# A change to a kernel

A Trainium2 kernel in raw Bass. Each change is traced through the code before it is run; then its result is given, and at the end why.

## The inputs

From the reference program:

~~~python
D_MODEL = 1024
BATCH = 1
SEQ = 512
DEPTH = 1
DEC_BATCH = 8
DEC_SEQ = 4
PAST_LEN = 4096
PAGE_SIZE = 128
CONF_DIM = D_MODEL // 2
CONF_KW = 31
SSM_DINNER = D_MODEL
SSM_HEADDIM = 64
SSM_HEADS = SSM_DINNER // SSM_HEADDIM
SSM_GROUPS = 2
SSM_DSTATE = 128
SSM_KW = 4
SSM_CHUNK = 128
SSM_CONV_DIM = SSM_DINNER + 2 * SSM_GROUPS * SSM_DSTATE
GMLP_DIM = D_MODEL // 2
GMLP_GROUPS = 4
GMLP_CHUNK = 128
D_FF = 2816
FFN_KW = 3
N_BRANCH = 3
EPS = 1e-6
IN_DIM = 2 * CONF_DIM + SSM_DINNER + SSM_CONV_DIM + SSM_HEADS + 2 * GMLP_DIM
kernel_name = "hybrid_conformer_ssd_gmlp_decoder_step"
~~~

The reference program's inputs, by name, type and shape:

~~~text
x_prompt: float32 [1, 512, 1024]
x_sample: float32 [8, 4, 1024]
state_conv_a: float32 [1, 8, 30, 512]
state_ssm: float32 [1, 8, 16, 64, 128]
state_conv_ssm: float32 [1, 8, 3, 1536]
state_conv_ffn: float32 [1, 8, 2, 2816]
norm1_g: float32 [1, 1024]
w_in: float32 [1, 1024, 4624]
w_gate: float32 [1, 1024, 3072]
b_gate: float32 [1, 3072]
conf_conv_w: float32 [1, 31, 512]
conf_conv_b: float32 [1, 512]
conf_ln_g: float32 [1, 512]
conf_ln_b: float32 [1, 512]
conf_w_out: float32 [1, 512, 1024]
ssm_conv_w: float32 [1, 4, 1536]
ssm_conv_b: float32 [1, 1536]
ssm_dt_bias: float32 [1, 16]
ssm_a_log: float32 [1, 16]
ssm_d: float32 [1, 16]
ssm_norm_g: float32 [1, 1024]
ssm_w_out: float32 [1, 1024, 1024]
gmlp_ln_g: float32 [1, 512]
gmlp_ln_b: float32 [1, 512]
gmlp_w_s: float32 [1, 4, 128, 128]
gmlp_b_s: float32 [1, 4, 128]
gmlp_w_out: float32 [1, 512, 1024]
w_o: float32 [1, 1024, 1024]
norm2_g: float32 [1, 1024]
ffn_w_up: float32 [1, 1024, 5632]
ffn_conv_w: float32 [1, 3, 2816]
ffn_conv_b: float32 [1, 2816]
ffn_w_down: float32 [1, 2816, 1024]
final_norm_g: float32 [1024]
~~~

## The kernel

This version passes the check below. Parts that the changes do not touch are left out, as marked.

~~~python
from contextlib import ExitStack
import numpy as np
import concourse.bass as bass
from concourse import mybir
F32 = mybir.dt.float32
F32R = mybir.dt.float32r
ACT = mybir.ActivationFunctionType
ALU = mybir.AluOpType
P = 128
D, SEQ, NB, TS = 1024, 512, 8, 4
SMP = NB * TS
TOK = SEQ + SMP
HALF = TOK // 2
KD = D // P
CONF, CKW = 512, 31
HEADS, HD, STATE, SKW, XBC = 16, 64, 128, 4, 1536
FF, FKW = 2816, 3
NF = FF // P
FFA = 12
FFB = NF - FFA
CH = 128
NCH = SEQ // CH
EPS = 1e-6
SLOTS = 4
WARM = (24, 2, 3, 8)
SAMPLES_AFTER = (0, 0, 0, 1, 1, 2, 2, 2)
H0_BUFS = 4
# ... lines 28 to 34 stand in the diff
ELEM = KD * P
PHASES = [
    ("A", 2, (8, 8, 8, 8), 1),
    ("VU", 2, (8, 8, 8, 8), 1),
    ("X", 3, (8, 8, 8, 8), 1),
    ("G2", 4, (8, 4, 8, 4), 1),
    ("G0", 4, (8, 4, 8, 4), 1),
    ("Z", 2, (8, 8, 8, 8), 1),
    ("G1", 4, (8, 8, 8, 8), 1),
    ("WO", 2, (8, 8, 8, 8), 1),
    ("U1", 6, (8, 8, 8, 8), 1),
    ("D1", 4, (6, 6, 6, 6), 2),
    ("U2", 5, (8, 8, 8, 8), 1),
    ("D2", 4, (5, 5, 5, 5), 2),
]
class Phase:
    def __init__(self, name, quads, kb, per_block, quad0, pair0):
        self.name, self.quads, self.kb, self.per_block = name, quads, kb, per_block
        self.quad0, self.pair0 = quad0, pair0
        self.pairs_per_quad = 2 // per_block
    def pair(self, i, s):
        if self.per_block == 2:
            return i + self.pair0
        return i * 2 + (self.pair0 + s // 2)
    def acc(self, s):
        return s // 2 if self.per_block == 2 else s % 2
def phases():
    out, q, p = {}, 0, 0
    for name, quads, kb, per_block in PHASES:
        out[name] = Phase(name, quads, kb, per_block, q, p)
        q += quads
        p += quads * (2 // per_block)
    return out
PARAM_BLOCKS = [("norm1_g", KD), ("b_gate", 3 * KD), ("conf_w", 4 * CKW), ("conf_b", 4), ("conf_ln_g", 4),
                ("conf_ln_b", 4), ("ssm_w", 12 * SKW), ("ssm_b", 12), ("ssm_g", KD), ("ssm_d", KD),
                ("gmlp_ln_g", 4), ("gmlp_ln_b", 4), ("norm2_g", KD), ("ffn_w", NF * FKW), ("ffn_b", NF),
                ("final_g", KD)]
PARAM_AT, _n = {}, 0
for _name, _k in PARAM_BLOCKS:
    PARAM_AT[_name] = _n
    _n += _k
N_PARAM = _n
def line(k):
    return k - 1 + SEQ + NB * (k - 1 + TS)
def loop(e, lo, hi, body):
    if hi - lo == 1:
        body(lo)
    elif hi > lo:
        with e.Fori(lo, hi) as i:
            body(i)
# ... lines 85 to 94 left out
def build(nc, ins, outs):
    ph = phases()
    order = [x[0] for x in PHASES]
    with ExitStack() as ctx:
        def sb(name, shape, dt=F32):
            return ctx.enter_context(nc.sbuf_tensor(name, shape, dt))
        sems = {}
        def sem(name):
            if name not in sems:
                sems[name] = ctx.enter_context(nc.semaphore(name))
            return sems[name]
# ... lines 106 to 113 left out
        mixed = sb("mixed", [P, KD, TOK])
        ca = sb("ca", [P, 4, TOK])
        temps = sb("temps", [P, 6, 576])
# ... lines 117 to 131 left out
        with ExitStack() as early:
            part0, part1, part2 = (early.enter_context(nc.sbuf_tensor(f"part{n}", [P, 8 * TOK], F32))
                                   for n in range(3))
        branch = sb("branch", [P, 24, TOK], F32R)
# ... lines 136 to 148 left out
        v_sb = mixed[:, 0:4]
        (line_a,) = carve(part1, (P, 4, line(CKW)))
        vnat, ws_t, bs, ws_s = carve(part2, (P, 5, CONF), (P, 4, CH), (P, 4, CH), (SMP, 4, SMP))
        (h_chunk,) = carve(part0, (P, NCH, D))
# ... lines 153 to 158 left out
        z_s = vnat[:, 0].rearrange("p (a n) -> p a n", n=SMP)[:, 0:KD]
# ... lines 160 to 168 left out
        def T(r, n=TOK):
            return temps[:, r, 0:n]
        dt_rows = temps[0:HEADS, 5, 0:TOK]
# ... lines 172 to 174 left out
        misc = ctx.enter_context(nc.psum_tensor("misc", [P, 4, 512], F32))
# ... lines 176 to 225 left out
        def split_hi(act, p, i, s):
            n = p.kb[s] * P
            act.wait_ge(w_landed[s], i * 16 + (p.quad0 + 1) * 16)
            act.activation(w_split[:, s, 0, 0:n], w_raw[:, s, 0:n], ACT.Copy).then_inc(w_hi[s], 1)
# ... lines 230 to 324 left out
        def _(sp):
# ... lines 326 to 331 left out
            for j in range(4):
                sp.dma_start(samples(line_a[:, j], CKW - 1 + SEQ, CKW)[:, :, 0:CKW - 1],
# ... lines 334 to 353 left out
            for j in range(4):
                sp.dma_start(outs["conv_a_p"][:, j], line_a[:, j, SEQ:SEQ + CKW - 1]).then_inc(sem("stored_a"), 16)
                sp.dma_start(outs["conv_a_s"][:, j], samples(line_a[:, j], CKW - 1 + SEQ, CKW)[:, :, TS:])\
# ... lines 357 to 402 left out
        def _(pool):
# ... lines 404 to 415 left out
            def history(hist, f, par, k, conv, taps, done):
                wait(pool, conv, f * taps - taps)
                pool.tensor_copy(samples(temps[:, par], k - 1 + SEQ, k)[:, :, 0:k - 1], pick(hist, f)).then_inc(done, 1)
            def tails(tail, f, par, k, done):
                n = k - 1
                dst = pick(tail, f)
                pool.tensor_copy(dst[:, 0:n], temps[:, par, SEQ:SEQ + n]).then_inc(done, 1)
                pool.tensor_copy(dst[:, n:].rearrange("p (b t) -> p b t", b=NB),
                                 samples(temps[:, par], n + SEQ, k)[:, :, TS:]).then_inc(done, 1)
            pool.memset(eps[:, :], EPS).then_inc(sem("eps_set"), 1)
            pool.memset(temps[0:64, 5, 0:TOK], 0.0).then_inc(sem("rows_zero"), 1)
            pool.memset(line_a[:, :, 0:CKW - 1], 0.0).then_inc(sem("zeros_a"), 1)
# ... lines 428 to 438 left out
            pool.memset(temps[:, 0:2, 0:SKW - 1], 0.0).then_inc(sem("zeros_x"), 1)
            def merge(name, n0):
                p = ph[name]
                def work(i, r):
# ... lines 443 to 447 left out
                    pool.tensor_tensor(pick(mixed, j), pick(mixed, j), T(2), ALU.add).then_inc(sem("merged"), 1)
# ... lines 449 to 469 left out
            pool.memset(temps[:, 0:2, 0:FKW - 1], 0.0).then_inc(sem("zeros_f"), 1)
# ... lines 471 to 486 left out
        def _(act):
            def hi_blocks(name, n, src, dst):
                for j in range(n):
                    act.wait_ge(sem(name + "_f32"), j + 1)
                    act.activation(dst(j), src(j), ACT.Copy).then_inc(sem(name + "_hi"), 1)
# ... lines 492 to 507 left out
            hi_blocks("n1", KD, norm_block, lambda j: h_split[:, j, 0])
            split_hi(act, ph["A"], 0, 2)
            split_hi(act, ph["A"], 0, 3)
            def evac_a(i, s):
                if s % 2 == 0:
                    wait(act, acc_free[1], 2 * i + s // 2 - 1)
                    act.activation(halves(T(s // 2)), acc(0), ACT.Sigmoid).then_inc(acc_free[0], 1)
            act_phase(act, "A", evac_a, unroll=True)
            def evac_vu(i, s):
                a = s % 2
                act.activation(halves((v_sb if i == 0 else u_sb)[:, s]), acc(a), ACT.Gelu_apprx_tanh)\
                    .then_inc(acc_free[a], 1)
            act_phase(act, "VU", evac_vu, unroll=True)
            def to_line(a, r, k):
                for n, (src, dst) in enumerate(zip(acc_pieces(a), line_pieces(temps[:, r], k))):
                    ins_ = act.activation(dst, src, ACT.Copy)
                ins_.then_inc(acc_free[a], 1)
            def silu_x(j):
                cv = temps[:, 2 + j % 2]
                act.wait_ge(sem("x_conv"), (SKW - 1) * (j + 1))
                act.activation(xbc[:, j, 0:SEQ], cv[:, 0:SEQ], ACT.Silu, bias=param("ssm_b", j))
                act.activation(xbc[:, j, SEQ:TOK].rearrange("p (b t) -> p b t", b=NB),
                               conv_pieces(cv, SKW)[2], ACT.Silu, bias=param("ssm_b", j)).then_inc(sem("xbc_done"), 1)
            def evac_x(i, s):
                b = 4 * i + s
                wait(act, sem("x_conv"), (SKW - 1) * (b - 1))
                if b < 2:
                    act.wait_ge(acc_free[1], 4)
                act.activation(tail_x[:, b].rearrange("p (g t) -> p g t", g=NB + 1), acc_tails(s % 2, SKW), ACT.Copy)\
                    .then_inc(sem("tail_x"), 1)
                act.activation(samples(temps[:, s % 2], SKW - 1 + SEQ, SKW)[:, :, 0:SKW - 1], hist_x[:, b], ACT.Copy)
                to_line(s % 2, s % 2, SKW)
                act.wait_ge(acc_free[s % 2], ph["X"].pair(i, s) + 1)
                if b < 2:
                    act.wait_ge(sem("zeros_x"), 1)
                n = line(SKW) - SKW + 1
                act.activation(T(2 + s % 2, n), temps[:, s % 2, 0:n], ACT.Copy, scale=param("ssm_w", b * SKW))\
                    .then_inc(sem("x_first"), 1)
            def beside_x(i, s):
                b = 4 * i + s
                if b >= 1:
                    silu_x(b - 1)
                if b == 1:
                    root("gl", CONF)
                if b == 2:
                    act.wait_ge(sem("dt_sum"), 1)
                    act.activation(dt_rows[:, 0:SEQ], misc[0:HEADS, 2], ACT.Copy)
                    act.activation(dt_rows[:, SEQ:TOK], misc[0:HEADS, 1, 0:SMP], ACT.Copy).then_inc(sem("dt_rows"), 1)
                if b == 5:
                    act.wait_ge(sem("dt_abs"), 1)
# ... lines 558 to 569 stand in the diff
            def gmlp_hi(g):
                act.wait_ge(sem("gm_f32"), g + 1)
                act.activation(branch[:, gmlp_at(g)[0]], u_sb[:, g], ACT.Copy).then_inc(sem("gm_hi"), 1)
            act.wait_ge(sem("hist_landed"), 32)
            act_phase(act, "X", evac_x, unroll=True, between=beside_x)
            silu_x(11)
            def evac_branch(name, g, n0):
                def evac(i, s):
                    j = i * 2 + s // 2
                    if s % 2 == 0:
                        if g == 2:
                            wait(act, acc_free[1], ph["G2"].pair0 + j - 1 if j >= 2 else 0)
                        else:
                            wait(act, sem("merged"), j + (n0 - 1))
                        act.activation(halves(T(s // 2)), acc(0), ACT.Sigmoid,
                                       bias=param("b_gate", i * 2 + (8 * g + s // 2))).then_inc(acc_free[0], 1)
                    elif g != 2:
                        wait(act, sem("merged"), j + n0)
                        act.activation(halves(T(2)), acc(1), ACT.Copy).then_inc(acc_free[1], 1)
                return evac
            def beside_g2(i, s):
                if (i, s) == (0, 2):
                    act.wait_ge(sem("to_end_arg"), 2)
                    act.activation(small[:, TO_END], small[:, TO_END], ACT.Exp).then_inc(sem("dec_exp"), 1)
                    act.activation(small[:, DECAY, 0:NCH * HEADS], small[:, TOTAL, 0:NCH * HEADS], ACT.Exp)\
                        .then_inc(sem("dec_exp"), 1)
                if (i, s) == (0, 2):
                    act.wait_ge(sem("a_turned"), 1)
                    act.activation(a_split[0:HEADS, 0:SEQ], misc[0:HEADS, 2], ACT.Copy)
                    act.activation(a_split[0:HEADS, SEQ:TOK], misc[0:HEADS, 3, 256:256 + SMP], ACT.Copy)\
                        .then_inc(sem("a_hi"), 1)
                if (i, s) == (2, 0):
                    root("cf", CONF)
                if (i, s) in ((2, 2), (2, 3)):
                    for j in (2 * s - 4, 2 * s - 3):
                        act.wait_ge(sem("cf_scaled"), j + 1)
                        act.wait_ge(sem("stored_a"), 16 * 8)
                        act.activation(ca[:, j], ca[:, j], ACT.Silu, bias=param("conf_ln_b", j))\
                            .then_inc(sem("cf_f32"), 1)
                        act.wait_ge(sem("cf_f32"), j + 1)
                        act.activation(branch[:, conf_at(j)[0]], ca[:, j], ACT.Copy).then_inc(sem("cf_hi"), 1)
                if i == 3:
                    act.wait_ge(sem("cf_lo"), 4)
                    act.wait_ge(sem("xb_turned"), s + 1)
                    act.activation(bnat[:, s], misc[:, 2, 0:2 * STATE], ACT.Copy).then_inc(sem("bnat"), 1)
            act.wait_ge(sem("xbc_done"), 12)
            p = ph["G2"]
            ev = evac_branch("G2", 2, 0)
            for i in range(p.quads):
                act_quad(act, p, i, (p, i + 1) if i + 1 < p.quads else after(p), ev, beside_g2)
# ... lines 620 to 636 left out
            def beside_z(i, s):
                if (i, s) == (0, 1):
                    act.wait_ge(sem("xb_turned"), NCH + 1)
                    act.activation(b_stack[0:32], misc[0:SMP, 2, 0:2 * STATE], ACT.Copy)
                    act.activation(b_stack[32:64], misc[0:SMP, 2, 0:2 * STATE], ACT.Copy).then_inc(sem("bnat"), 1)
                if (i, s) == (0, 2):
                    act.wait_ge(sem("s_diff"), 1)
                    act.activation(temps[0:SMP, 4, 0:512], temps[0:SMP, 4, 0:512], ACT.Exp).then_inc(sem("s_exp"), 1)
                    act.activation(T(5, 512), misc[:, 0], ACT.Exp).then_inc(sem("s_exp"), 1)
                    act.wait_ge(sem("xw"), NCH + 1)
                    act.activation(xw_stack[0:32], xw_s, ACT.Copy)
                    act.activation(xw_stack[64:96], xw_s, ACT.Copy).then_inc(sem("xw_hi"), 1)
# ... lines 649 to 656 left out
            def merged_hi(blocks):
                for j in blocks:
                    act.wait_ge(sem("merged"), 9 + j)
                    act.activation(branch[:, mixed_at(j)[0]], mixed[:, j], ACT.Copy).then_inc(sem("mx_hi"), 1)
# ... lines 661 to 667 left out
            def up(name, f0):
                p = ph[name]
                def quad(i, ahead):
                    for r in range(2):
# ... lines 672 to 684 left out
                        act.activation(pick(branch, i * 2 + r), T(4 + r), ACT.Copy).then_inc(sem("f_hi"), 1)
# ... lines 686 to 699 left out
        def _(pe):
            def channel_sum(src, done):
                for half in range(2):
                    mm = pe.matmul(misc[:, half, 0:HALF], ones, src[:, tokens(half)], start=True, stop=True)
                mm.then_inc(done, 1)
            groups = [(h * HALF + o, n) for h in range(2) for o, n in ((0, P), (P, P), (HALF - P, HALF - 2 * P))]
            def token_sum(src):
                for c, (t0, _) in enumerate(groups):
                    mm = pe.matmul(misc[:, 3, c:c + 1], src[:, t0:t0 + P], ones[:, 0:1], start=True, stop=True)
                mm.then_inc(sem("rms_sum"), 1)
            def keep_warm(n):
                for _ in range(n):
                    pe.matmul(misc[:, 2, 0:P], ones, ident, start=True, stop=True)
            def spread_rms(name):
                pe.wait_ge(sem("rms_inverse"), nth(name))
                for c, (t0, n) in enumerate(groups):
                    at = t0 % HALF + P - n
                    mm = pe.matmul(misc[:, c // 3, at:at + n], rms[:, 1, c:c + 1].to_broadcast([P, P]),
                                   ident[:, P - n:P], start=True, stop=True)
                mm.then_inc(sem("rms_spread"), 1)
            def lo_ready(name, slots=(0,)):
                def ready(s, k):
                    if s == slots[0]:
                        pe.wait_ge(sem(name + ("_lo", "_lo_odd")[k % 2]), k // 2 + 1)
                return ready
            def in_order(name, slots):
                def ready(s, k):
                    if s in slots:
                        pe.wait_ge(sem(name), k + 1 + slots[s])
                return ready
            pe.wait_ge(sem("consts_landed"), 16)
            keep_warm(WARM[0])
            pe.wait_ge(sem("n1_added"), KD - 1)
            token_sum(T(2))
            keep_warm(WARM[1])
            spread_rms("n1")
            keep_warm(WARM[2])
            p = ph["A"]
            pe_quad(pe, p, 0, h_rhs, lo_ready("n1"))
            pe_quad(pe, p, 1, h_rhs)
            def turn_dt():
                pe.wait_ge(sem("dt_rows"), 1)
                for c in range(NCH):
                    pe.transpose(misc[:, 2, c * HEADS:(c + 1) * HEADS], dt_rows[:, c * CH:(c + 1) * CH],
                                 ident[0:HEADS, 0:HEADS])
                pe.transpose(misc[0:SMP, 2, NCH * HEADS:(NCH + 1) * HEADS], dt_rows[:, SEQ:TOK],
                             ident[0:HEADS, 0:HEADS]).then_inc(sem("dt_raw"), 1)
            def turn_vn():
                pe.wait_ge(sem("vn_done"), 4)
                for c in range(NCH):
                    if c == 2:
                        pe.wait_ge(sem("dt_read"), 1)
# ... lines 752 to 757 stand in the diff
                mm.then_inc(sem("v_turned"), 1)
            def mix_tokens(pieces):
                pe.wait_ge(sem("vnat"), NCH + 1)
                pe.wait_ge(sem("ws_masked"), 2)
                for g in pieces:
                    b0 = 2 * (g % 2)
                    if g >= 2:
                        pe.wait_ge(sem("mix_read"), g - 1)
                    for c in range(NCH):
                        pe.matmul(misc[:, b0, c * CH:(c + 1) * CH], vnat[:, c, g * P:(g + 1) * P], ws_t[:, g],
                                  start=True, stop=True)
                    pe.matmul(misc[:, b0 + 1, 0:SMP], vnat[0:SMP, NCH, g * P:(g + 1) * P], ws_s[:, g],
                              start=True, stop=True).then_inc(sem("mix"), 1)
            n4 = NCH * HEADS
            def cumulate():
                pe.wait_ge(sem("adt"), 1)
                pe.wait_ge(sem("mix_read"), 4)
                pe.matmul(misc[:, 3, 0:n4], tri, small[:, ADT, 0:n4], start=True, stop=True)
                pe.matmul(misc[0:SMP, 3, n4:n4 + HEADS], mask_s[:, 0], small[0:SMP, ADT, n4:n4 + HEADS],
                          start=True, stop=True)
                pe.matmul(misc[:, 3, 80:80 + n4], ones, small[:, ADT, 0:n4], start=True, stop=True)
                pe.matmul(misc[0:SMP, 3, 80 + n4:160], mask_s[:, 1], small[0:SMP, ADT, n4:n4 + HEADS],
                          start=True, stop=True).then_inc(sem("cum"), 1)
            def turn_rows():
                pe.wait_ge(sem("to_end_arg"), 2)
                for c in range(NCH):
                    pe.transpose(misc[0:HEADS, 2, c * CH:(c + 1) * CH], small[:, A_CUM, c * HEADS:(c + 1) * HEADS],
                                 ident)
                pe.transpose(misc[0:HEADS, 3, 256:256 + SMP], small[0:SMP, A_CUM, n4:n4 + HEADS],
                             ident[0:SMP, 0:SMP]).then_inc(sem("a_turned"), 1)
            def turn_xb(c):
                if c == 0:
                    pe.wait_ge(sem("cf_scaled"), 4)
                    pe.wait_ge(sem("a_rows"), 1)
                elif c < NCH:
                    pe.wait_ge(sem("xdt"), 2 * c)
                    pe.wait_ge(sem("bnat"), c)
                rows, cols = (P, slice(c * CH, (c + 1) * CH)) if c < NCH else (SMP, slice(SEQ, TOK))
                for j in range(KD):
                    pe.transpose(misc[0:rows, j // 4, (j % 4) * P:(j % 4 + 1) * P], xbc[:, j, cols], ident)
                for g in range(2):
                    mm = pe.transpose(misc[0:rows, 2, g * P:(g + 1) * P], xbc[:, 8 + g, cols], ident)
                mm.then_inc(sem("xb_turned"), 1)
            def chunk_sum(c):
                if c == 0:
                    pe.wait_ge(sem("xdt"), 2 * NCH)
                    pe.wait_ge(sem("bnat"), NCH)
                pe.wait_ge(sem("xw"), c + 1)
                for g in range(2):
# ... lines 807 to 819 left out
            def spread(h):
                if h == 0:
                    pe.wait_ge(sem("cbm"), 2)
                if h >= 2:
                    pe.wait_ge(sem("a_exp"), h - 1)
                pe.matmul(misc[:, h % 2], head_of[0:48, h:h + 1].to_broadcast([48, P]), a_split[0:48, 0:SEQ],
                          start=True, stop=True).then_inc(sem("a_spread"), 1)
            def y_head(h):
                b0, rows = 2 + (h // 2) % 2, slice((h % 2) * HD, (h % 2 + 1) * HD)
                if h == 0:
                    pe.wait_ge(sem("chunk_state"), 2 * NCH)
                if h % 2 == 0 and h >= 4:
                    pe.wait_ge(sem("y_sum"), h // 2 - 1)
                pe.wait_ge(sem("mix_head"), h + 1)
                pe.wait_ge(sem("c_decayed"), h + 1)
                for c in range(NCH):
                    cols = slice(c * CH, (c + 1) * CH)
                    mm = pe.matmul(misc[rows, b0, cols], xdt[:, c, h * HD:(h + 1) * HD], T(4 + h % 2, SEQ)[:, cols],
                                   start=True, stop=(c == 0))
                    if c:
                        mm = pe.matmul(misc[rows, b0, cols], h_chunk[:, c - 1, h * HD:(h + 1) * HD],
                                       c_dec[:, h % 2, cols], start=False, stop=True)
                mm.then_inc(sem("y_head"), 1)
            def project_dt():
                pe.wait_ge(sem("dt_w"), 1)
                for k in range(KD):
                    for n, (wp, xp) in enumerate(((0, 0), (0, 1), (1, 0))):
                        for bank, cols in ((2, slice(0, SEQ)), (1, slice(SEQ, TOK))):
                            mm = pe.matmul(misc[0:HEADS, bank, 0:cols.stop - cols.start], w_dt_split[:, wp, k],
                                           h_split[:, k, xp, cols],
                                           start=(k == 0 and n == 0), stop=(k == KD - 1 and n == 2))
                mm.then_inc(sem("dt_sum"), 1)
            def beside_u(s):
                if s == 1:
                    pe.wait_ge(sem("gl_sum"), 1)
                    channel_sum(T(4), sem("gl_mean"))
            pe_quad(pe, ph["VU"], 0, h_rhs)
            pe_quad(pe, ph["VU"], 1, h_rhs, between=beside_u)
            def beside_x(i):
                def between(s):
                    if (i, s) == (0, 0):
                        pe.wait_ge(sem("gl_sq"), 1)
                        token_sum(T(4))
                    if (i, s) == (0, 1):
                        project_dt()
                    if (i, s) == (0, 3):
                        pe.wait_ge(sem("dt_rows"), 1)
                        spread_rms("gl")
                    if (i, s) == (1, 0):
# ... lines 869 to 874 stand in the diff
                        cumulate()
                return between
            for i in range(ph["X"].quads):
                pe_quad(pe, ph["X"], i, h_rhs, between=beside_x(i))
            def beside_g2(i):
                def between(s):
                    if (i, s) == (0, 1):
                        turn_rows()
                    if (i, s) == (1, 2):
                        pe.wait_ge(sem("cf_sum"), 1)
                        channel_sum(T(4), sem("cf_mean"))
                    if (i, s) == (2, 0):
                        pe.wait_ge(sem("a_rows"), 1)
                        pe.wait_ge(sem("cf_sq"), 1)
                        token_sum(T(4))
                    if (i, s) == (2, 1):
                        spread_rms("cf")
                    if i == 3:
                        turn_xb(s)
                return between
            p = ph["G2"]
            rhs = merge_rhs(gmlp_at)
            for i in range(p.quads):
                pe_quad(pe, p, i, rhs, in_order("gm_lo", {1: 0}) if i == 0 else None, beside_g2(i))
            heads = head_groups()
            def beside_g0(i):
                def between(s):
                    if i == 0:
                        chunk_sum(s)
                    if (i, s) == (1, 0):
                        cb_products()
                    k = 4 * i + s
                    for h in heads[k - 1] if k else ():
                        y_head(h)
                    for h in heads[k]:
                        spread(h)
                return between
            p = ph["G0"]
            rhs = merge_rhs(conf_at)
            for i in range(p.quads):
                pe_quad(pe, p, i, rhs, in_order("cf_lo", {1: 0}) if i == 0 else None, beside_g0(i))
            def turn_samples():
                pe.wait_ge(sem("a_exp"), HEADS)
                pe.wait_ge(sem("y_sum"), 8)
                turn_xb(NCH)
                for g in range(2):
                    mm = pe.matmul(misc[0:SMP, 3, g * SMP:(g + 1) * SMP], xbc[:, 8 + g, SEQ:TOK],
                                   xbc[:, 10 + g, SEQ:TOK], start=True, stop=True)
                mm.then_inc(sem("cb"), 1)
# ... lines 924 to 929 left out
            def y_new_tokens():
                pe.wait_ge(sem("s_mix"), 1)
                pe.wait_ge(sem("b_masked"), 1)
                for h in range(HEADS):
                    rows = slice((h % 2) * HD, (h % 2 + 1) * HD)
                    mm = pe.matmul(misc[rows, 2, 256 + (h // 2) * SMP:256 + (h // 2 + 1) * SMP], xdt_s[:, h * HD:(h + 1) * HD],
                                   temps[0:SMP, 4, h * SMP:(h + 1) * SMP], start=True, stop=True)
# ... lines 937 to 999 left out
        def _(dve):
# ... lines 1001 to 1003 left out
                ins_.then_inc(sem("dve_chain"), 1)
                dve.wait_ge(sem("dve_chain"), chained[0])
# ... lines 1006 to 1018 left out
                dve.reciprocal(rms[:, 1], rms[:, 0]).then_inc(sem("rms_inverse"), 1)
            def rstd(name):
                inverse(name)
                dve.wait_ge(sem("rms_spread"), nth(name))
            dve.wait_ge(sem("rows_zero"), 1)
            link(dve.tensor_copy(a_split[:, :], temps[0:64, 5, 0:TOK]))
            for j in range(1, KD):
                dve.wait_ge(sem("n1_sq"), j + 1)
                if j >= 2:
                    dve.wait_ge(sem("n1_added"), j - 1)
                dve.tensor_tensor(T(2), T(0) if j == 1 else T(2), T(j % 2), ALU.add).then_inc(sem("n1_added"), 1)
            rstd("n1")
            dve.wait_ge(sem("params_landed"), 16)
            def scaled(name):
                return lambda j: dve.scalar_tensor_tensor(out=halves(norm_block(j)), in0=halves(xbc[:, j]),
                                                          scalar=param(name, j), in1=stat, op0=ALU.mult, op1=ALU.mult)
            operand("n1", KD, scaled("norm1_g"), norm_block, h_parts)
            dve.wait_ge(sem("small_landed"), 16 * 6)
            dve.tensor_copy(head_of[:, :], heads_f32[:, :])
            link(dve.tensor_copy(w_dt_split[:, 0], w_dt[:, :, :]))
            dve.tensor_tensor(w_dt_split[:, 1], w_dt[:, :, :], w_dt_split[:, 0].bitcast(F32), ALU.subtract)\
                .then_inc(sem("dt_w"), 1)
            def lo(name, i, s):
                split_lo(dve, ph[name], i, s)
            order_next = {"A": ("VU", 0), "VU": ("X", 0), "X": ("G2", 0)}
            def lo_ahead(name, i, s):
                if i + 1 < ph[name].quads:
                    lo(name, i + 1, s)
                else:
                    lo(*order_next[name], s)
            next_tap = [0, 0, 0, 0]
            tap_at = [0, 0, 0, 0]
            last = [None]
            ready = [0]
            def conf_taps(n):
                for _ in range(n):
                    open_ = [b for b in range(ready[0]) if next_tap[b] < CKW]
                    if not open_:
                        return
                    b = min(open_, key=lambda b: (b == last[0], b // 2, next_tap[b]))
                    t, last[0] = next_tap[b], b
                    next_tap[b] += 1
                    w = param("conf_w", b * CKW + t)
                    src, dst = line_a[:, b, t:t + SEQ], ca[:, b, 0:SEQ]
                    if t == 0:
                        ins_ = dve.tensor_scalar(dst, src, w, param("conf_b", b), ALU.mult, ALU.add)
                    else:
                        dve.wait_ge(sem("dve_chain"), tap_at[b])
                        ins_ = dve.scalar_tensor_tensor(out=dst, in0=src, scalar=w, in1=dst,
                                                        op0=ALU.mult, op1=ALU.add)
# ... lines 1069 to 1075 stand in the diff
                w = params[:, PARAM_AT["conf_w"] + b * CKW:PARAM_AT["conf_w"] + (b + 1) * CKW]
                for t in range(TS):
                    ins_ = dve.tensor_tensor(products[:, :, t], ln[:, :, t:t + CKW],
                                             w.unsqueeze(1).to_broadcast([P, NB, CKW]), ALU.mult)
                link(ins_)
                new = ca[:, b, SEQ:TOK]
                link(dve.tensor_reduce(new.rearrange("p (b t) -> p b t", b=NB), products, mybir.AxisListType.X,
                                       ALU.add))
                chained[0] += 1
                dve.tensor_scalar(new, new, param("conf_b", b), None, ALU.add).then_inc(sem("dve_chain"), 1)
            dve.wait_ge(sem("zeros_a"), 1)
            dve.wait_ge(sem("hist_a_landed"), 64)
            for b in range(4):
                lo_ahead("A", b // 2, 2 * (b % 2))
                conf_taps(TAPS_A[0])
                dve.wait_ge(acc_full[1], b + 1)
                dve.wait_ge(acc_free[0], b + 1)
                for src, sig, dst in zip(acc_pieces(1), [T(b % 2)[:, 0:HALF], T(b % 2)[:, HALF:SEQ],
                                                         T(b % 2)[:, SEQ:].rearrange("p (b t) -> p b t", b=NB)],
                                         line_pieces(line_a[:, b], CKW)):
                    ins_ = dve.tensor_tensor(dst, src, sig, ALU.mult)
                ins_.then_inc(acc_free[1], 1)
                dve.wait_ge(acc_free[1], b + 1)
                ready[0] = b + 1
                lo_ahead("A", b // 2, 2 * (b % 2) + 1)
                conf_taps(TAPS_A[1])
            for s in range(SLOTS):
                lo_ahead("VU", 0, s)
                conf_taps(TAPS_V)
            def mask_mixes():
                dve.wait_ge(sem("gmlp_landed"), 16 * GMLP_LOADS)
                dve.tensor_tensor(ws_t, ws_t, tri.unsqueeze(1).to_broadcast([P, 4, CH]), ALU.mult)\
                    .then_inc(sem("ws_masked"), 1)
                dve.tensor_tensor(ws_s, ws_s, mask_s[:, 0].unsqueeze(1).to_broadcast([SMP, 4, SMP]), ALU.mult)\
                    .then_inc(sem("ws_masked"), 1)
            def x_conv(f):
                par, n = f % 2, line(SKW) - SKW + 1
                dve.wait_ge(sem("x_first"), f + 1)
                cv = T(2 + par, n)
                for t in range(1, SKW):
                    src, w = temps[:, par, t:t + n], param("ssm_w", f * SKW + t)
                    if t > 1:
                        conf_taps(1)
                        dve.wait_ge(sem("x_conv"), f * (SKW - 1) + t - 1)
                    dve.scalar_tensor_tensor(out=cv, in0=src, scalar=w, in1=cv, op0=ALU.mult, op1=ALU.add)\
                        .then_inc(sem("x_conv"), 1)
                lo_ahead("X", f // 4, f % 4)
            def four_sum(src, done):
                link(dve.tensor_tensor(T(4), src[:, 0], src[:, 1], ALU.add))
# ... lines 1125 to 1151 left out
                dve.memset(small[:, X_DT], 0.0).then_inc(sem("dve_chain"), 1)
                dve.wait_ge(sem("dve_chain"), chained[0])
# ... lines 1154 to 1180 left out
                                         op0=ALU.mult, op1=ALU.mult).then_inc(sem("adt"), 1)
            def gmlp_lo(g):
                dve.wait_ge(sem("gm_hi"), g + 1)
                dve.tensor_tensor(branch[:, gmlp_at(g)[1]], u_sb[:, g], branch[:, gmlp_at(g)[0]].bitcast(F32),
                                  ALU.subtract).then_inc(sem("gm_lo"), 1)
            def gmlp_mixed(g):
                b0 = 2 * (g % 2)
                dve.wait_ge(sem("mix"), g + 1)
                wait(dve, sem("gm_f32"), g)
                dve.tensor_tensor(T(4, SEQ).rearrange("p (c t) -> p c t", c=NCH),
                                  misc[:, b0].rearrange("p (c t) -> p c t", c=NCH),
                                  bs[:, g].unsqueeze(1).to_broadcast([P, NCH, CH]), ALU.add)
                dve.tensor_tensor(temps[:, 4, SEQ:TOK].rearrange("p (b t) -> p b t", b=NB),
                                  misc[:, b0 + 1, 0:SMP].rearrange("p (b t) -> p b t", b=NB),
                                  bs[:, g, 0:TS].unsqueeze(1).to_broadcast([P, NB, TS]), ALU.add)\
                    .then_inc(sem("mix_read"), 1)
                dve.wait_ge(sem("mix_read"), g + 1)
                dve.tensor_tensor(u_sb[:, g], u_sb[:, g], T(4), ALU.mult).then_inc(sem("gm_f32"), 1)
            def read_sums():
                dve.wait_ge(sem("cum"), 1)
                dve.tensor_copy(small[:, A_CUM, 0:n4], misc[:, 3, 0:n4])
                dve.tensor_copy(small[0:SMP, A_CUM, n4:], misc[0:SMP, 3, n4:n4 + HEADS])
                dve.tensor_copy(small[:, TOTAL, 0:n4], misc[:, 3, 80:80 + n4])
                link(dve.tensor_copy(small[0:SMP, TOTAL, n4:], misc[0:SMP, 3, 80 + n4:160]))
                chained[0] += 1
                dve.memset(small[:, TO_END, n4:], 0.0).then_inc(sem("dve_chain"), 1)
                dve.tensor_tensor(small[:, TO_END, 0:n4], small[:, TOTAL, 0:n4], small[:, A_CUM, 0:n4], ALU.subtract)\
                    .then_inc(sem("to_end_arg"), 1)
                dve.wait_ge(sem("dve_chain"), chained[0])
                dve.tensor_tensor(small[0:SMP, TO_END, n4:], small[0:SMP, TOTAL, n4:], small[0:SMP, A_CUM, n4:],
                                  ALU.subtract).then_inc(sem("to_end_arg"), 1)
            def split_rows():
                dve.wait_ge(sem("a_hi"), 1)
                dve.tensor_tensor(a_split[32:48, 0:SEQ], misc[0:HEADS, 2], a_split[0:HEADS, 0:SEQ].bitcast(F32),
                                  ALU.subtract)
                dve.tensor_tensor(a_split[32:48, SEQ:TOK], misc[0:HEADS, 3, 256:256 + SMP],
                                  a_split[0:HEADS, SEQ:TOK].bitcast(F32),
                                  ALU.subtract).then_inc(sem("a_rows"), 1)
            for s in range(SLOTS):
                lo_ahead("VU", 1, s)
                conf_taps(TAPS_U[s])
                if s == 0:
                    dve.wait_ge(acc_free[0], 6)
                    dve.wait_ge(acc_free[1], 6)
                    four_sum(v_sb, sem("gl_sum"))
                if s == 2:
                    center(v_sb, "gl")
            for f in range(12):
                x_conv(f)
# ... lines 1230 to 1238 stand in the diff
                    scale(v_sb, "gl", "gmlp_ln_g", sem("vn_scaled"))
                    dve.wait_ge(sem("vn_scaled"), 4)
                    for j in range(4):
                        dve.tensor_scalar(v_sb[:, j], v_sb[:, j], param("gmlp_ln_b", j), None, ALU.add)\
                            .then_inc(sem("vn_done"), 1)
# ... lines 1244 to 1256 stand in the diff
            def merge_first(j):
                p = ph["G2"]
                dve.wait_ge(acc_free[0], p.pair0 + j + 1)
                dve.wait_ge(acc_full[1], p.pair0 + j + 1)
                if j == 0:
                    dve.wait_ge(sem("v_turned"), NCH + 1)
                    dve.wait_ge(sem("stored_v"), 16)
                dve.tensor_tensor(halves(mixed[:, j]), acc(1), halves(T(j % 2)), ALU.mult).then_inc(acc_free[1], 1)
            def g2_slot(i, s):
                if s % 2:
                    merge_first(2 * i + s // 2)
                if i + 1 < ph["G2"].quads:
                    lo("G2", i + 1, s)
            read_sums()
            for i in range(2):
                for s in range(SLOTS):
                    g2_slot(i, s)
                    if (i, s) == (0, 3):
                        split_rows()
                    if (i, s) == (1, 1):
                        conf_taps(4 * CKW)
                        dve.wait_ge(sem("dve_chain"), chained[0])
                        four_sum(ca, sem("cf_sum"))
                    elif (i, s) == (1, 3):
                        center(ca, "cf")
                    else:
                        conf_taps(TAPS_G2)
            g2_slot(2, 0)
            inverse("cf")
            g2_slot(2, 1)
            scale(ca, "cf", "conf_ln_g", sem("cf_scaled"))
            g2_slot(2, 2)
            dve.wait_ge(sem("stored_a"), 16 * 8)
            def conf_lo(j):
                dve.wait_ge(sem("cf_hi"), j + 1)
                dve.tensor_tensor(branch[:, conf_at(j)[1]], ca[:, j], branch[:, conf_at(j)[0]].bitcast(F32),
                                  ALU.subtract).then_inc(sem("cf_lo"), 1)
            conf_lo(0)
            conf_lo(1)
            g2_slot(2, 3)
            conf_lo(2)
            conf_lo(3)
            def x_times_dt(c):
                rows = P if c < NCH else SMP
                dve.wait_ge(sem("xb_turned"), c + 1)
                for r in range(2):
                    dst = (xdt[:, c] if c < NCH else xdt_s)[:, r * 512:(r + 1) * 512]
                    dve.tensor_tensor(dst.rearrange("p (h d) -> p h d", h=8),
                                      misc[0:rows, r].rearrange("p (h d) -> p h d", h=8),
# ... lines 1306 to 1375 left out
            def y_times_z(b):
# ... lines 1377 to 1379 left out
                dve.tensor_copy(z_s[:, b], temps[:, b % 2, SEQ:TOK]).then_inc(sem("yz"), 1)
# ... lines 1381 to 1388 left out
            def sample_decays():
                mixs = temps[0:SMP, 4, 0:512]
# ... lines 1391 to 1440 left out
            for r in range(2):
                rows = slice(r * HD, (r + 1) * HD)
                ins_ = dve.tensor_tensor(ys[rows].rearrange("p (j i) -> p j i", j=KD),
                                         misc[rows, 2, 0:KD * SMP].rearrange("p (j i) -> p j i", j=KD),
                                         temps[rows, 5, 0:512].rearrange("p (j r i) -> p j r i", j=KD, r=2)[:, :, r],
# ... lines 1446 to 1456 left out
            for n in (4, 2, 1):
                dst = ys[:, 0:n * SMP] if n > 1 else temps[:, 2, SEQ:TOK]
# ... lines 1459 to 1474 left out
            for j in range(KD):
                dve.wait_ge(sem("mx_hi"), j + 1)
                dve.tensor_tensor(branch[:, mixed_at(j)[1]], mixed[:, j], branch[:, mixed_at(j)[0]].bitcast(F32),
# ... lines 1478 to 1489 left out
            def up(name, f0):
                p = ph[name]
                def quad(i):
                    for r in range(2):
# ... lines 1494 to 1498 left out
                        for t in range(FKW):
                            src, w = temps[:, r, t:t + n_out], param("ffn_w", i * (2 * FKW) + ((f0 + r) * FKW + t))
# ... lines 1501 to 1509 left out
                        for src, sil, dst in zip(acc_pieces(1), conv_pieces(temps[:, 2 + r], FKW),
# ... lines 1511 to 1544 left out
def kernel(**inputs):
# ... lines 1546 to 1598 left out
    shapes = {
        "y": (P, KD, TOK), "conv_a_p": (P, 4, CKW - 1), "conv_a_s": (P, 4, NB, CKW - 1),
# ... lines 1601 to 1625 left out
~~~

## The check

Each version is built for the chip and then run in the instruction-level simulator with its race detector on. The run must end, and the outputs must be finite and agree with the reference within bounds. A version can fail by a data race, a semaphore race, a deadlock, NaN or inf, wrong values, a read of memory that it has not written, or a refusal by the build. The simulator fills memory that was never written with NaN and refuses most reads of bytes that still belong to an earlier tile.

## Change 1, to the kernel above

~~~diff
--- before.py
+++ after.py
@@ -28,7 +28,7 @@
 TAPS_A = (7, 7)
 TAPS_V = 6
 TAPS_U = (3, 7, 0, 2)
-TAPS_X = (4, 4, 4, 4, 2, 3, 2, 4, 4, 2, 2, 4)
+TAPS_X = (5, 4, 5, 2, 3, 1, 3, 3, 2, 2, 1, 1)
 TAPS_G2 = 3
 GMLP_LOADS = 2 + NB
 HEADS_AFTER = (0, 0, 0, 0, 0, 1, 1, 2, 1, 2, 1, 2, 2, 1, 2, 1)
@@ -558,12 +558,12 @@
                     act.activation(small[:, EXPN], small[:, ABS], ACT.Exp, scale=-1.0).then_inc(sem("dt_exp"), 1)
                     act.activation(bias_rows[:, 1], bias_rows[:, 1], ACT.Exp).then_inc(sem("dt_exp"), 1)
                 if b == 6:
-                    for c in range(NCH + 1):
+                    for c in range(NCH):
                         act.wait_ge(sem("v_turned"), c + 1)
-                        if c < NCH:
-                            act.activation(vnat[:, c], misc[:, c], ACT.Copy).then_inc(sem("vnat"), 1)
-                        else:
-                            act.activation(vnat[0:SMP, c], misc[0:SMP, 0], ACT.Copy).then_inc(sem("vnat"), 1)
+                        act.activation(vnat[:, c], misc[:, c], ACT.Copy).then_inc(sem("vnat"), 1)
+                if b == 7:
+                    act.wait_ge(sem("v_turned"), NCH + 1)
+                    act.activation(vnat[0:SMP, NCH], misc[0:SMP, 0], ACT.Copy).then_inc(sem("vnat"), 1)
                 if b >= 10:
                     gmlp_hi(2 * (b - 10))
                     gmlp_hi(2 * (b - 10) + 1)
@@ -752,6 +752,7 @@
                     for j in range(4):
                         mm = pe.transpose(misc[:, c, j * P:(j + 1) * P], v_sb[:, j, c * CH:(c + 1) * CH], ident)
                     mm.then_inc(sem("v_turned"), 1)
+            def turn_vn_samples():
                 pe.wait_ge(sem("vnat"), 1)
                 for j in range(4):
                     mm = pe.transpose(misc[0:SMP, 0, j * P:(j + 1) * P], v_sb[:, j, SEQ:TOK], ident)
@@ -869,6 +870,8 @@
                         turn_dt()
                     if (i, s) == (1, 2):
                         turn_vn()
+                    if (i, s) == (1, 3):
+                        turn_vn_samples()
                     if i == 2 and s < 2:
                         mix_tokens((0, 1) if s == 0 else (2, 3))
                     if (i, s) == (2, 3):
@@ -1069,7 +1072,7 @@
                     chained[0] += 1
                     tap_at[b] = chained[0]
                     ins_.then_inc(sem("dve_chain"), 1)
-            products = temps[:, 4:6].rearrange("p r n -> p (r n)")[:, 0:SMP * CKW]\
+            products = mixed[:, 4:6].rearrange("p r n -> p (r n)")[:, 0:SMP * CKW]\
                 .rearrange("p (b t k) -> p b t k", b=NB, t=TS)
             def conf_samples(b):
                 ln = samples(line_a[:, b], CKW - 1 + SEQ, CKW)
@@ -1230,9 +1233,8 @@
                 conf_taps(TAPS_X[f])
                 if f == 2:
                     inverse("gl")
-                if f in (7, 8):
-                    conf_samples(2 * f - 14)
-                    conf_samples(2 * f - 13)
+                if f in (5, 9, 10, 11):
+                    conf_samples(max(f - 8, 0))
                 if f == 3:
                     mask_mixes()
                 if f == 4:
@@ -1244,13 +1246,14 @@
                     dt_read()
                 if f == 6:
                     softplus()
-                if f == 9:
+                if f == 8:
                     gmlp_mixed(0)
                     gmlp_mixed(1)
+                if f == 9:
+                    gmlp_mixed(2)
+                    gmlp_mixed(3)
                 if f == 10:
-                    gmlp_mixed(2)
                     gmlp_lo(0)
-                    gmlp_mixed(3)
                     gmlp_lo(1)
             gmlp_lo(2)
             gmlp_lo(3)
~~~

### Trace

1. Hunks in order.
 - `TAPS_X` gets new per-f tap counts on the Vector queue (`ca`, `line_a`, `dve_chain`).
 - ACT `beside_x`: the fifth vnat copy (misc bank 0, rows 0:32) moves from b == 6 to b == 7.
 - PE: `turn_vn` is cut in two. The sample transposes into misc bank 0 become `turn_vn_samples`.
 - PE `beside_x`: `turn_vn_samples()` is called at (1, 3).
 - `products` moves from temps rows 4:6 to `mixed[:, 4:6]`.
 - `conf_samples` moves from f = 7, 8 to f = 5, 9, 10, 11.
 - `gmlp_mixed(0/1)` moves from f = 9 to 8, and `(2/3)` from 10 to 9. `gmlp_lo(0/1)` stays at 10.

2. Do the taps still reach 4 × 31 = 124?
 - A: `TAPS_A[0]` at b = 0 finds `ready[0] == 0`, so the first entry yields 3 × 7 = 21 and the second 4 × 7 = 28, giving 49.
 - V adds 24, giving 73. U adds 3+7+0+2 = 12, giving 85.
 - X adds 2 per f inside `x_conv` plus `TAPS_X[f]`: 92, 98, 105, 109, 114, 117, 122, then 124 in f = 7.
 - The old counts gave 91, 97, 103, 109, 113, 118, 122, 124, also ending in f = 7. Any remainder would meet `conf_taps(4 * CKW)` before `four_sum(ca...)`.
 - Each tap with t > 0 waits on `tap_at[b]`, so a changed choice of b still sees its accumulator landed. The counts are sound.

3. Sample indices: `conf_samples(max(f - 8, 0))` gives 5→0, 9→1, 10→2, 11→3. Each b occurs once. All four `line_a` blocks are ready since phase A, and the history was awaited with `hist_a_landed` 64. Output goes to `ca[:, b, SEQ:TOK]`, while taps touch `ca[:, b, 0:SEQ]`, so they are disjoint. The last increments are covered by `dve.wait_ge(sem("dve_chain"), chained[0])` before `four_sum(ca, ...)`.

4. Shape of `products`: `mixed[:, 4:6]` is 2 × 544 = 1088 contiguous elements, and 32 × 31 = 992 are taken. The row merge is legal because whole rows are taken. Operands are fp32 SBUF at the same partitions as before. The Trainium skill's PSUM page does not come into it.

5. Is anything live in `mixed` blocks 4 and 5 from f = 5 to f = 11?
 - `v_sb = mixed[:, 0:4]` stops at block 3; `scale`, the bias add and the transposes use only that part.
 - `merge_first(j)` writes blocks 4 and 5 only from `g2_slot(2, ...)`, later on the same Vector queue and after `link` on each reduce's input writers and later chain waits.
 - `merge` and `merged_hi` come later still.
 - The allocation of `u_sb` is left out. It is written in VU quad 1 and read in `gmlp_mixed`, so an alias there would corrupt it. No printed line places it in `mixed`. The same gap holds for `norm_block`, whose n1 reads end with the n1 operand split before this. The printed code shows no conflict.

6. Reuse of `products` between calls: the four multiplies end in `link(ins_)`, the reduce is itself linked, and the bias add does not read products. For b = 1 the first multiply follows a completed reduce. The Vector page's warning about an unfenced read after write is met by these chain waits.

7. Does a later `conf_samples` read overwritten `line_a` bytes? `line_a` lies in part1, which `branch` overlays. The conf hi copies wait for `cf_scaled` and `stored_a`, the former after f = 11. The gmlp copies start at b = 10, and `gmlp_at` is defined out of sight. In part2 they would hit vnat. Part0 holds `h_chunk`, first used in G0. Taking part0, part1 is untouched. Stores to `conv_a` only read `line_a`.

8. Bank 0 and `v_turned`.
 - PE at (1, 2) transposes c = 0..3 into banks 0..3, giving `v_turned` 1..4. ACT at b = 6 copies them, giving `vnat` 1..4.
 - PE at (1, 3) waits `vnat` ≥ 1, the ACT read of bank 0, then writes bank 0 and increments to 5.
 - ACT at b = 7 waits `NCH + 1` = 5, then makes `vnat` 5.
 - ACT may be reading banks 1..3 while PE writes bank 0, which are separate banks, so no collision under the PSUM rule. Ordinary slot matmuls go to the accumulators.

9. Can ACT at b = 7 and PE at (1, 3) block each other? The slot (1, 3) matmuls need accumulator 1 freed by evac b = 5, and quad 1 weights split during quad 0. `turn_vn` needs `vn_done` (f = 4) and `dt_read` (f = 5), and f = 5 needs `x_first` 6 from evac b = 5. None of these needs ACT b = 7. The chain runs forward.

10. `gmlp_mixed(0)` at f = 8: `x_conv(8)` waits `x_first` 9, from PE slot (2, 0). `mix_tokens((0, 1))` in the same between position waits `vnat` 5 and `ws_masked` 2 (f = 3), neither from Vector f ≥ 8. It has no `mix_read` wait for g < 2. Bank 0 was read by the b = 7 copy under `vnat` 5. Vector therefore receives `mix` 1 and 2.

11. `gmlp_mixed(2)` at f = 9: PE at (2, 1) waits `mix_read` 1 for g = 2 and 2 for g = 3, both from f = 8. Could placing it before `x_first` 10 matter? Whether the between call precedes or follows the slot's matmuls, Vector f = 8 depends only on slot (2, 0). `mix` 3 and 4 then arrive. The old placement at f = 9 for g = 0 was the tighter one.

12. ACT `gmlp_hi(0), (1)` at b = 10 need `gm_f32` 2, from f = 8; at b = 11 they need 4, from f = 9. Vector `gmlp_lo(0)` at f = 10 needs `gm_hi` 1. ACT b = 10 needs `x_conv` of f = 9 only, so no cycle. `gmlp_lo(2), (3)` follow the loop as before. `cumulate` at (2, 3) waits `mix_read` 4, now earlier.

13. Temps row 4: `gmlp_mixed(0)` at f = 8 writes T(4). The earlier reader is PE `token_sum(T(4))` at (0, 0), whose result passed through the "gl" inverse at f = 2. Row 5 (`dt_rows`), written by ACT at b = 2 and read by `turn_dt`, is no longer touched by products. `softplus` at f = 6 works from `small`, with its hidden parts unchanged.

14. Weighing. No count, bank, or chain fails in the printed lines. The riskiest new access is the write of `products` into `mixed[:, 4:6]`. It is closed by `v_sb = mixed[:, 0:4]` and by the chain waits before `merge_first(4)`. The residual doubt is the unseen home of `u_sb`. The forecast is a pass.

Verdict before the run: it passes the check (chance of passing: 86 in 100).

### Result

The version passed the check.

## Why change 1 passed

A near version failed with a data race:

~~~text
RaceCondition: Single-core race (core 0)
WRITE(branch) without proper synchronization with prior op READ(part0) which is DVE instruction #279, but this WRITE is only synchronized with DVE instructions through #273.
Prior Instruction I-8563 : DVE TensorReduce wait:S[dve_chain]>=155 out=[dt.float32@ca_set+1056:[[2176, 128], [1, 32]]] in=[dt.float32@part0_set:[[4352, 128], [31, 32], [1, 31]]] op=AluOpType.add axis=AxisListType.X  update:S[dve_chain]++1
Current Instruction I-1418 : ACT Activation wait:S[gm_f32]>=1 out=[dt.float32r@branch_set:[[13056, 128], [1, 544]]] in=[dt.float32@u_sb_set:[[2176, 128], [1, 544]], 0, 1, 0] func=ActivationFunctionType.Copy  update:S[gm_hi]++1
~~~

From that version to this one:

~~~diff
--- before.py
+++ after.py
@@ -1073,5 +1073,5 @@
                     tap_at[b] = chained[0]
                     ins_.then_inc(sem("dve_chain"), 1)
-            products = part0[:, 0:SMP * CKW]\
+            products = mixed[:, 4:6].rearrange("p r n -> p (r n)")[:, 0:SMP * CKW]\
                 .rearrange("p (b t k) -> p b t k", b=NB, t=TS)
             def conf_samples(b):
~~~

The place most easily broken is the scratch for `conf_samples`. `gmlp_mixed(0)` now runs at f = 8 and raises `gm_f32` to 1, while samples 1, 2 and 3 are computed at f = 9, 10 and 11. ACT's `gmlp_hi(0)` waits only for that count and then writes `branch`, which is allocated after the `early` stack that held `part0`, `part1` and `part2` has closed.

The near version kept `products` in `part0`. Its message names a DVE TensorReduce reading `part0_set` (#279) and an ACT Activation writing `branch_set` under `wait:S[gm_f32]>=1`, synchronized only through DVE #273. The output `ca_set+1056` equals 544 + 512, so the reduce is sample block b = 1, run at f = 9.

Here the scratch is `mixed[:, 4:6]`. `mixed` comes from `sb(...)` on the outer stack and is still live when `branch` is allocated, so no `branch` write can reach it. Inside `mixed`, `v_sb = mixed[:, 0:4]` ends at block 3. `merge_first(4)` and `merge_first(5)` write later on the same Vector queue, after waits on `dve_chain`. The deciding rule, that overlaid bytes need an ordered last reader before the new writer, comes from the message; the overlay comes from the code.

On a chip. No chip run of this version is shown, and a pass in the simulator leaves that open.

The trace in hindsight. The forecast was right. Step 5 decided it, by clearing `mixed` blocks 4 and 5. No step said that the move also keeps the scratch off the bytes `branch` overlays; step 7 raised that overlay for `line_a`, `vnat` and `h_chunk`, not for the scratch.

Step 9 is false in "`dt_read` (f = 5)": by the hunk's line numbers and indentation, `dt_read()` stands under `if f == 4:`. Step 11 is false in "The old placement at f = 9 for g = 0 was the tighter one": the wait on `mix` 1 now comes at f = 8, one block earlier, so the new one is tighter.

Steps 5, 7 and 13 leaned on left-out lines. The pass settles for the simulator the doubt over where `u_sb` lives.

To carry over. When scratch reads are moved past a semaphore increment that releases another engine's writes, check that the scratch's bytes are not overlaid by the tensor that engine then writes.
